# A change to a kernel

A Trainium2 kernel in raw Bass. Each change is traced through the code before it is run; then its result is given, and at the end why.

## The inputs

From the reference program:

~~~python
D_MODEL = 1024
BATCH = 1
SEQ = 256
DEPTH = 1
GRID_W = 64
CTX_LEN = 256
EPS = 1e-6
DN_HEADS = 4
DN_DK = 128
DN_DV = 128
DN_KEY = DN_HEADS * DN_DK
DN_VAL = DN_HEADS * DN_DV
DN_CONV = 3
CHUNK = 64
SC_WIDTH = 512
SC_CONV = 3
FN_GROUPS = 4
FN_GROUP_DIM = 128
FN_WIDTH = FN_GROUPS * FN_GROUP_DIM
N_BRANCH = 3
D_FF = ((8 * D_MODEL // 3 + 255) // 256) * 256
IN_SIZES = (2 * DN_KEY + DN_VAL, DN_VAL, 4 * DN_HEADS, 3 * SC_WIDTH, FN_WIDTH)
N_IN = 2 * DN_KEY + DN_VAL + DN_VAL + 4 * DN_HEADS + 3 * SC_WIDTH + FN_WIDTH
DEPTH_2 = 2
HEAD_DIM = 64
ROPE_BASE = 10000.0
CHUNK_2 = 128
D_RET = D_MODEL // 2
D_MLSTM = D_MODEL // 2
H_RET = D_RET // HEAD_DIM
H_MLSTM = D_MLSTM // HEAD_DIM
CONV_W = 3
AB_IN = 4 * D_RET + 4 * D_MLSTM + 4 * H_MLSTM
AB_SPLITS = tuple(int(s) for s in np.cumsum([D_RET] * 4 + [D_MLSTM] * 4))
H_ATTN = D_MODEL // HEAD_DIM
H_KV = 4
GQA_G = H_ATTN // H_KV
WINDOW = 128
BLK = 128
ATTN_IN = D_MODEL + 2 * H_KV * HEAD_DIM
def setup_inputs(seed=0):
    out = dict(first_inputs(seed))
    for name, value in second_inputs(seed + 1).items():
        if name != "x":
            out[name + "_2"] = value
    return out
def setup_inputs(seed=0):
    import zlib
    import numpy as np
    out = dict(_drawn_inputs(seed))
    spreads = {}
    factors = {'ctx': 12.032,
     'c_ctx': 20.693,
     'norm1_g': 6.198,
     'dn_a_log': 2.978,
     'dn_onorm_g': 35.307,
     'b_gate': 8.0,
     'norm2_g': 8.0,
     'final_g': 2.683,
     'norm_w_2': 5.555,
     'ret_norm_w_2': 8.0,
     'mlstm_conv_b_2': 64.0,
     'mlstm_norm_w_2': 46.26,
     'attn_q_norm_w_2': 21.458,
     'attn_k_norm_w_2': 8.0,
     'attn_sink_2': 8.0}
    for name, (base, spread) in spreads.items():
        noise = np.random.default_rng([zlib.crc32(name.encode()), seed]).standard_normal(out[name].shape)
        drawn = base * np.exp(spread * noise) if base else spread * noise
        out[name] = jnp.asarray(drawn.astype(out[name].dtype))
    for name, factor in factors.items():
        out[name] = (out[name] * factor).astype(out[name].dtype)
    return out
~~~

## The kernel

This version passes the check below. Parts that the changes do not touch are left out, as marked.

~~~python
import numpy as np
import concourse.bass as bass
import concourse.mybir as mybir
F32 = mybir.dt.float32
F32R = mybir.dt.float32r
ALU = mybir.AluOpType
ACT = mybir.ActivationFunctionType
AX = mybir.AxisListType
P = 128
D = 1024
KD = D // P
L = 256
T = 2 * L
CH = 128
NC = T // CH
# ... lines 16 to 37 left out
def _columns(parts):
    at, n = {}, 0
    for name, w in parts:
        at[name] = (n, n + w)
# ... lines 42 to 50 left out
ALL_POOL = ("z", "scc", "sx", "sb", "fn", "mg", "mv", "mo")
def make_plan():
    tile, chunks, entries, entry_of, fences = {}, [], [], {}, []
    def add(*key):
        tile[key] = len(tile)
# ... lines 56 to 61 left out
    def entry(words, keys):
# ... lines 63 to 67 left out
        by = 1 if keys[0][0] in ALL_POOL else len(entries) % 2
# ... lines 69 to 147 left out
    for b, (gate, y) in enumerate((("g1", "ysc"), ("g2", "yfn"))):
# ... lines 149 to 156 left out
    for s in range(NC):
        two = (2 * s, 2 * s + 1)
        for n in two:
            add("GR", n)
            add("KK", n)
        for n in two:
# ... lines 163 to 167 left out
        for lv in range(1, LV):
            for n in two:
                add("Y", n, lv)
            for n in two:
# ... lines 172 to 174 left out
            for n in two:
# ... lines 176 to 178 left out
        for n in two:
            add("W", n)
        for n in two:
            add("V", n)
        for n in two:
            if s >= 2:
                add("O", n)
        for n in two:
# ... lines 187 to 242 left out
            add("rss", i)
    split("w_mg", 0, [("mg", 0)])
    for half in range(2):
        by_token("w_abv", 2 + half, [("mv", half, c) for c in range(NC)])
    for j in range(2):
        split("w_ab", 10 + j, [("mo", 2 * j), ("mo", 2 * j + 1)])
# ... lines 249 to 268 stand in the diff
                add("MU", n)
    for n in (6, 7):
        add("MX", n)
    load("w_abo", 0, [("abo", 0), ("abo", 1)])
    mod(2)
    add("mss", 0)
# ... lines 275 to 327 left out
def build(nc, dram, out):
# ... lines 329 to 332 left out
    def sb(name, shape, at=None, dt=F32):
        n = int(np.prod(shape[1:]))
        start = words[0] if at is None else at
        assert start + n <= limit, (name, start + n, limit)
        if at is None:
            words[0] += n
        return nc.alloc_sbuf_tensor_at(name, list(shape), dt, offset=base + 4 * start)
# ... lines 340 to 353 left out
    tiny = sb("tiny", [P, 320])
# ... lines 355 to 363 left out
    h_at = words[0]
    h_hi = sb("h_hi", [P, KD, T], dt=F32R)
    h_lo = sb("h_lo", [P, KD, T], dt=F32R)
    arena = words[0]
# ... lines 368 to 377 left out
    sqh = sb("sqh", [P, KD, T], h_at)
# ... lines 379 to 399 left out
    B = {name: sb("d_" + name, [P, 2, 4, CH], a2 + 1024 * i) for i, name in enumerate(DB)}
    B["E"] = sb("d_E", [P, 2, 4, CH], arena + 8192)
    B["aT"] = sb("d_aT", [P, 2, 4, CH], spare)
# ... lines 403 to 410 left out
    GRb = sb("GRb", [P, 2, 4, CH], arena + 9216)
    St = sb("St", [P, 2, 4, P], a2 + 8192)
    ogate = sqh[:, :, 0:L]
    zsave = sb("zsave", [P, 4, L], h_at - 4096)
    RM = sb("RM", [P, T], h_at - 4096 + 1024)
    GT = sb("GT", [P, NC, P], h_at - 4096 + 1536)
# ... lines 417 to 422 left out
    lq = sb("lq", [P, 4, T], arena)
    lk = sb("lk", [P, 4, T], arena + 2048)
    vext = sb("vext", [P, NC, 4, 2, 65], arena + 8192)
    lkt = sb("lkt", [P, NC, 4, P], arena + 12288)
    gb = sb("gb", [P, 4, T], arena + 14336)
    rout = sb("rout", [P, 4, T], arena + 16384)
    mout = sb("mout", [P, 4, T], arena + 18432)
    work = arena + 20480
# ... lines 431 to 433 left out
    Wb = sb("Wb", [P, 8, P], work)
    qd = sb("qd", [P, 2, 4, P], arena + 5120)
    kd2 = sb("kd2", [P, 2, 4, P], work)
    tin2 = tiny
    rfin = sb("rfin", [P, L], arena + 21504)
    tfin = sb("tfin", [P, 64], arena + 21760)
    cfin = tiny[:, 48:56]
# ... lines 441 to 443 left out
    cy2 = sb("cy2", [P, 2, 520], work)
    rM = sb("rM", [P, T], spare)
    rAE = sb("rAE", [P, T], spare + 512)
    rNM = sb("rNM", [P, T], arena + 21504)
    Ctok = sb("Ctok", [P, NC, P], h_at + 1536)
    aR = sb("aR", [P, 2, 4, P], h_at + 2048)
    den = sb("den", [P, P], h_at + 3072)
# ... lines 451 to 464 stand in the diff
    aq = sb("aq", [P, KD, L], arena)
    ak = sb("ak", [P, 2, T], arena + 2048)
    va = sb("va", [P, NC, 2, P], arena + 8192)
    aoh = sb("aoh", [P, KD, L], h_at, F32R)
    aol = sb("aol", [P, KD, L], h_at + 2048, F32R)
    window = sb("window", [P, 4 * L], arena + 12288)
# ... lines 471 to 477 left out
    nsink = tiny[:, 128:144]
    nqnw = tiny[:, 144:145]
    rinv = sb("rinv", [P, 2, P], arena + 19456)
    otmp = sb("otmp", [P, 2, P], arena + 19456 + 2 * P)
    def K2(name):
        a, b = C2[name]
        return c2[:, a:b]
# ... lines 485 to 494 left out
    def sem(name):
        if name not in named:
            named[name] = nc.alloc_semaphore(name)
        return named[name]
    def full(eng, *key):
        eng.wait_ge(psum_full, tile[key] + 1)
    def evacuated(eng, *key):
        eng.wait_ge(bank_free[tile[key] % BANKS], tile[key] // BANKS + 1)
    def bank(*key):
        return ps[:, tile[key] % BANKS, :]
    def free(ins, *key):
        ins.then_inc(bank_free[tile[key] % BANKS], 1)
    def chunk_landed(eng, n):
        eng.wait_ge(landed[n % RAW], 16 * (n // RAW + 1))
    def entry_split(eng, e):
        eng.wait_ge(lo_ready[entries[e]["by"]], entries[e]["nth"])
# ... lines 511 to 524 left out
        def link(ins):
            own[who] += 1
            ins.then_inc(s, 1)
            eng.wait_ge(s, own[who])
        return link
    def chunk_of(s):
        return (s, (1, 0, 3, 2)[s])
    def vbf(i):
        return B["vb"][:, i].rearrange("p a b -> p (a b)")
    def softplus_act(act, link, name, r, midway=None):
        act.wait_ge(sem(name + "_x"), 1)
        link(nc.scalar.activation(r[:, 1, :], r[:, 0, :], ACT.Abs))
        nc.scalar.activation(r[:, 1, :], r[:, 1, :], ACT.Exp, scale=-1.0).then_inc(sem(name + "_e"), 1)
# ... lines 538 to 542 left out
        V = nc.vector
# ... lines 544 to 553 left out
    def scan_dve(dve, src, dst, op, start, done):
        V = nc.vector
        for d in range(2):
            rr = slice(32 * d, 32 * d + 32)
            turn = 1 if d == 0 else -1
            for c in range(NC):
                tk = slice(CH * c, CH * c + CH)
                ins = V.tensor_tensor_scan(dst[rr, tk][:, ::turn], CA("ones")[rr, :], src[rr, tk][:, ::turn], start,
# ... lines 562 to 564 left out
    HALF = (slice(0, 64), slice(64, P))
# ... lines 566 to 579 left out
    def _(sp):
# ... lines 581 to 584 left out
        for n, ch in enumerate(chunks):
# ... lines 586 to 606 left out
    def _(pool):
        link = linker(pool, "pool", pool_own)
        def lo(e):
            if entries[e]["by"]:
# ... lines 611 to 618 left out
        for s in range(NC):
            for lv in range(1, LV - 1):
                for d in range(2):
# ... lines 622 to 630 left out
                    nc.gpsimd.tensor_tensor(Xc[:, d, lv % 2], Ac[:, d],
                                            mask.unsqueeze(1).to_broadcast([P, 4, 64]),
# ... lines 633 to 637 left out
        ahead("fo0", 3 * KD - 1)
        full(pool, "fo0", 3 * KD - 1)
        nc.gpsimd.memset(vext[:, :, :, :, 64:65], 1.0).then_inc(sem("v_ones"), 1)
        ahead("rg", 0)
        ahead("rg", 3)
        full(pool, "RU", 2)
# ... lines 644 to 649 stand in the diff
    @block.tensor
    def _(pe):
        nexts = [0]
        chunk_no = [0]
        slot_no = {}
        def begin(*key):
            t = tile[key]
            assert t == nexts[0], (key, t, nexts[0])
            nexts[0] += 1
            if t >= BANKS:
                pe.wait_ge(bank_free[t % BANKS], t // BANKS)
            return ps[:, t % BANKS, :]
        def close(ins):
            ins.then_inc(psum_full, 1)
# ... lines 664 to 671 left out
        def dense(key, xh, xl, nk, cols, before=None):
# ... lines 673 to 683 left out
        def by_token(what, half):
# ... lines 685 to 688 left out
            for c in range(NC):
                b = begin(what, half, c)
                tk = slice(CH * c, CH * c + CH)
                for k in range(KD):
                    e, o = (e0, 256 * k) if k < 4 else (e1, 256 * (k - 4))
                    w = slice(o, o + 256)
                    nc.tensor.matmul(b[:, 0:256], h_hi[:, k, tk], wh[e % SPLIT][:, w], start=(k == 0), stop=False)
                    nc.tensor.matmul(b[:, 0:256], h_hi[:, k, tk], wl[e % SPLIT][:, w], start=False, stop=False)
                    ins = nc.tensor.matmul(b[:, 0:256], h_lo[:, k, tk], wh[e % SPLIT][:, w], start=False,
# ... lines 698 to 867 left out
        for s in range(NC):
            two = (2 * s, 2 * s + 1)
# ... lines 870 to 872 left out
            for n in two:
                d, c = n % 2, cs[n % 2]
                tk = slice(CH * c, CH * c + CH)
# ... lines 876 to 898 left out
            for lv in range(1, LV - 1):
# ... lines 900 to 929 left out
                for n in two:
                    if lat and lv == 1:
                        tk = slice(CH * cs[n % 2], CH * cs[n % 2] + CH)
# ... lines 933 to 943 left out
                    ins = nc.tensor.matmul(b[near, 64 * i:64 * i + 64], B["A"][far, d, i, near],
                                           B["TT"][far, d, i, far], start=True, stop=True)
# ... lines 946 to 1025 left out
        for what, src, x in (("rswq", "rq", lq), ("rswk", "rk", lk)):
            for i in range(4):
                evacuated(pe, src, i)
                b = begin(what, i)
                close(nc.tensor.matmul(b[:, 0:L], K2("swap"), x[:, i, L:T], start=True, stop=True))
        def turn(what, src):
            for c in range(NC):
                b = begin(what, c)
                for i in range(4):
                    ins = nc.tensor.transpose(b[:, P * i:P * i + P], src[:, i, CH * c:CH * c + CH], ident)
# ... lines 1036 to 1043 left out
        def scores(what, key, c):
            b = [begin(what, key, e) for e in range(2)]
            tk = slice(CH * c, CH * c + CH)
            for t in range(4):
                for e, h in enumerate(HALF):
                    ins = nc.tensor.matmul(b[e][:, P * t:P * t + P], lk[h, t, tk], lq[h, t, tk], start=True, stop=True)
                    if t == 3:
                        close(ins)
        v_head = lambda c, t, e, n=64: vext[:, c, t, e, 0:n]
        evacuated(pe, "rv", 1, NC - 1)
        for s in range(NC):
            cf, cbk = chunk_of(s)
            scores("RS", s, cf)
            if s > 0:
# ... lines 1058 to 1061 left out
                for t in range(4):
                    for h in HALF:
# ... lines 1064 to 1068 left out
            for t in range(4):
                for e, h in enumerate(HALF):
                    ins = nc.tensor.matmul(b[h, P * t:P * t + P], v_head(cf, t, e), PTr[:, 4 * e + t, :],
                                           start=(t == 0), stop=(s == 0 and t == 3), skip_group_check=True)
            if s > 0:
                for t in range(4):
                    for h in HALF:
# ... lines 1076 to 1078 left out
            if s < 3:
                pe.wait_ge(sem("r_kd"), 2 * s + 2)
                b = begin("RU", s)
                for d, c in enumerate((cf, cbk)):
                    for t in range(4):
                        for e, h in enumerate(HALF):
                            o = 256 * d + 64 * t
                            ins = nc.tensor.matmul(b[h, o:o + 64], kd2[:, d, t, h], v_head(c, t, e),
# ... lines 1087 to 1101 left out
        turn("mkt", lk)
        pe.wait_ge(sem("mrows_ready"), 1)
        b = begin("mct", 0)
        for c in range(NC):
            ins = nc.tensor.transpose(b[:, P * c:P * c + P], scr[:, 5, CH * c:CH * c + CH], ident)
        close(ins)
        evacuated(pe, "mv", 1, NC - 1)
        def spread_dens(s):
            pe.wait_ge(sem("den_inv"), s + 1)
            b = [begin("MX", 2 * s + d) for d in range(2)]
            for t in range(4):
                for d, h in enumerate(HALF):
                    ins = nc.tensor.matmul(b[d][:, P * t:P * t + P], K2("pairx")[h, P * t:P * t + P], den[h, :],
                                           start=True, stop=True)
                    if t == 3:
                        close(ins)
        def rows_of(s):
            cc = chunk_of(s)
            lines = [slice(32 * d, 32 * d + 32) for d in range(2)]
            tk = [slice(CH * c, CH * c + CH) for c in cc]
            for g in range(2):
                b = [begin("MR", 2 * s + d, g) for d in range(2)]
                for i in range(4):
                    for d, rr in enumerate(lines):
                        r = 32 * d + 2 * i + g
                        ins = nc.tensor.matmul(b[d][:, P * i:P * i + P], ident[rr, r:r + 1].to_broadcast([32, P]),
# ... lines 1128 to 1140 stand in the diff
            b = begin("MD", s)
            groups = [(d, tp, slice(64 * d + 32 * tp, 64 * d + 32 * tp + 32)) for tp in range(2) for d in range(2)]
            for i in range(4):
                for d, tp, rr in groups:
                    t, e = tp + 2 * (i // 2), i % 2
                    ins = nc.tensor.matmul(b[rr, 0:P], K2("hot")[:, 7 - 2 * t - e:39 - 2 * t - e],
                                           mprob(s, d)[:, 4 * e + t, :], start=(i == 0), stop=(s == 0 and i == 3),
                                           skip_group_check=True)
            for i in range(2 if s > 0 else 0):
                for d, tp, rr in groups:
                    t = tp + 2 * i
                    ins = nc.tensor.matmul(b[rr, 0:P], NS[:, d, t, :], mquery(s)[:, d, t, :], start=False,
                                           stop=(i == 1), skip_group_check=True)
            close(ins)
        def numerator(n, c):
            s, d = n // 2, n % 2
            b = begin("MN", n)
            for t in range(4):
                for e, h in enumerate(HALF):
                    ins = nc.tensor.matmul(b[h, P * t:P * t + P], v_head(c, t, e), mprob(s, d)[:, 4 * e + t, :],
                                           start=(t == 0), stop=(s == 0 and t == 3), skip_group_check=True)
            for t in range(4 if s > 0 else 0):
                for h in HALF:
                    ins = nc.tensor.matmul(b[h, P * t:P * t + P], CN[h, d, t, 0:64], mquery(s)[h, d, t, :],
# ... lines 1165 to 1193 stand in the diff
            mod((2, 0, 1, 0)[i])
            pe.wait_ge(sem("msq"), i + 1)
            close(nc.tensor.matmul(begin("mss", i), CA("mean_64"), msq[:, i % 2, :], start=True, stop=True))
        mod()
        for m in range(KD):
            dense(("abo", m), lambda k: rmh[:, k, :], lambda k: rml[:, k, :], KD, ALL,
# ... lines 1200 to 1210 left out
        for i in range(2):
            evacuated(pe, "ak", i)
            close(nc.tensor.matmul(begin("aksw", i)[:, 0:L], K2("swap"), ak[:, i, L:T], start=True, stop=True))
        def query_sums(i):
# ... lines 1215 to 1221 left out
            close(nc.tensor.matmul(begin("aqsw", i)[:, 0:L], K2("swap"), aq[:, i, :], start=True, stop=True))
# ... lines 1223 to 1229 left out
        for u in range(-1, 16 + 2):
            if u + 1 < 16:
# ... lines 1232 to 1236 left out
                for hf, h in enumerate(HALF):
# ... lines 1238 to 1241 left out
            if 1 <= u <= 16:
# ... lines 1243 to 1251 left out
                for hf, h in enumerate(HALF):
                    by = tin4[:, (u - 1) % 3, 4 + hf:5 + hf].to_broadcast([P, 64])
                    ins = nc.tensor.matmul(b[h, 0:P], by, ident, start=True, stop=True)
                close(ins)
            if u >= 2:
# ... lines 1257 to 1262 left out
                for c in range(NC):
                    for hf, h in enumerate(HALF):
# ... lines 1265 to 1273 left out
    def _(act):
        link = linker(act, "act", act_own)
        A = nc.scalar.activation
        eps = S("eps")
        modn = [0]
        def hi(e):
# ... lines 1280 to 1284 left out
            A(wh[e % SPLIT][:, 0:x["words"]], part(e), ACT.Copy).then_inc(hi_ready, 1)
        ahead = splitter(hi)
        def mod(count=1):
            for _ in range(count):
                n = modn[0]
                modn[0] += 1
                if n < MODS:
                    full(act, "modrow", n)
                    free(A(modrow[:, n % 2, :], bank("modrow", n)[:, 0:256], ACT.Copy), "modrow", n)
        def square(name, k, nm_res, dst=sqh):
            for r, cc in nm_res:
                ins = A(dst[:, k, cc], r[:, k, :], ACT.Square)
# ... lines 1297 to 1305 left out
        def behind(name, m, of, nm_res, dst=sqh):
# ... lines 1307 to 1319 left out
        def decay(d, n):
            if d + n == 0:
                act.wait_ge(sem("ctx2_in"), 32)
            if n < 8:
                A((Wd if d == 0 else Wb)[:, 4 * (n % 2) + n // 2, :], K2("dist_f" if d == 0 else "dist_b"), ACT.Exp,
                  scale=S("lgb")[:, 8 * d + n:8 * d + n + 1])
            else:
                A(QD[:, d, n - 8, :], K2("pos_f" if d == 0 else "pos_b"), ACT.Exp,
                  scale=S("lgp")[:, 2 * (n - 8) + d:2 * (n - 8) + d + 1])
        CT, LT = (res_c, slice(0, L)), (res_l, slice(L, T))
        def final_squares(k):
            A(sqh[:, k, L:T], res_l[:, k, :], ACT.Square)
            A(sqh[:, k, 0:L], res_l[:, k, :], ACT.Square, scale=S("fing")[:, k:k + 1]).then_inc(sem("b1_sq"), 1)
        def ffn(nm, halves, early=None, after=None):
            c0 = T - L * halves
            for g, (k0, nk) in enumerate(GROUPS):
# ... lines 1336 to 1339 left out
                for j in range(k0, k0 + nk + 1):
# ... lines 1341 to 1351 left out
                    if j > k0:
                        i = j - 1
                        evacuated(act, "fb" + nm, i)
                        A(gh[:, i - k0, c0:T], sil[:, i % 4, c0:T], ACT.Copy).then_inc(sem("g_hi" + nm), 1)
# ... lines 1356 to 1376 left out
        for m in range(13):
# ... lines 1378 to 1385 left out
            if m >= 1:
                i = m - 1
                dst = qk[:, i, :] if i < 8 else vT[:, i - 8, :]
# ... lines 1389 to 1435 left out
        A(tiny[:, 64:96].rearrange("p (c x) -> p c x", c=NC)[:, :, 4:8], GT[:, :, 32:36],
          ACT.Exp).then_inc(sem("eG"), 1)
# ... lines 1438 to 1453 left out
        for gate, off, dst in (("g1", 8, gate0), ("g2", 16, sgate)):
# ... lines 1455 to 1462 left out
        for s in range(NC):
            cs = chunk_of(s)
            lat = s >= 2
            for d in range(2):
                n = 2 * s + d
                end = CH - 1 if d == 0 else 0
# ... lines 1469 to 1475 left out
                A(tiny[:, 160 + 4 * d:164 + 4 * d], GRb[:, d, :, end], ACT.Exp).then_inc(sem("eGl"), 1)
                act.wait_ge(sem("E1"), n + 1)
                A(tiny[:, 176 + 4 * d:180 + 4 * d], tiny[:, 168 + 4 * d:172 + 4 * d], ACT.Exp)
                A(B["E"][:, d], B["E"][:, d], ACT.Exp, scale=-1.0).then_inc(sem("D"), 1)
            mod(4)
            for lv in range(1, LV):
# ... lines 1482 to 1489 left out
                if lat and lv == 1:
                    for d in range(2):
                        n = 2 * s + d
                        act.wait_ge(sem("E2"), n - 3)
                        A(B["E"][:, d], B["E"][:, d], ACT.Exp, scale=-1.0).then_inc(sem("DT"), 1)
                if lat and lv == 2:
                    for d in range(2):
                        n = 2 * s + d
                        evacuated(act, "KQ", n)
                        A(B["E"][:, d], GRb[:, d], ACT.Exp).then_inc(sem("eGR"), 1)
# ... lines 1500 to 1524 left out
        for k in range(KD):
            evacuated(act, "ydn", k)
            A(mgh[:, k, :], merged[:, k, :], ACT.Copy).then_inc(sem("mg_hi"), 1)
# ... lines 1528 to 1536 left out
        A(tfin[:], bank("ss", "b1")[:, 64:P], ACT.Identity, scale=EPS)
# ... lines 1538 to 1542 left out
        A(rfin[:], bank("sp", "b1")[:, L:T], ACT.Copy).then_inc(sem("fin_copied"), 1)
        mod(2)
        shift("b1", 2, (CT, LT))
        for what, dst, sc in (("rq", lq, 1.0), ("rk", lk, 0.125)):
            for i in range(4):
                ahead(what, i)
                full(act, what, i)
                free(A(dst[:, i, :], bank(what, i), ACT.Copy, scale=sc), what, i)
        A(tin2[:, 32:40], S("lgp"), ACT.Exp, scale=float(CH))
        act.wait_ge(sem("kdec_log"), 1)
        A(tin2[:, 0:16], tin2[:, 16:32], ACT.Exp).then_inc(sem("decays"), 1)
        def values(what):
            for half in range(2):
                for c in range(NC):
                    ahead(what, half, c)
                    full(act, what, half, c)
                    free(A(vext[:, c, 2 * half:2 * half + 2, :, 0:64],
                           bank(what, half, c)[:, 0:256].rearrange("p (t i e) -> p t i e", i=2, e=64), ACT.Copy),
                         what, half, c)
        values("rv")
        for c in range(NC):
            full(act, "rkt", c)
            free(A(lkt[:, c], bank("rkt", c).rearrange("p (t e) -> p t e", t=4), ACT.Copy), "rkt", c)
# ... lines 1566 to 1581 left out
        def conv_rows(m):
# ... lines 1583 to 1587 left out
            free(A(cb2[:, m % 3, 1:1 + 2 * (L + 1)].rearrange("p (r w) -> p r w", r=2)[:, :, 0:L],
                   bank(what, i).rearrange("p (r w) -> p r w", r=2), ACT.Copy), what, i)
        def conv_silu(m):
            dst = lq[:, m, :] if m < 4 else lk[:, m - 4, :]
            act.wait_ge(sem("mconv_sum"), m + 1)
            A(dst.rearrange("p (r w) -> p r w", r=2),
# ... lines 1594 to 1613 left out
        free(A(scr[0:64, 1, :], bank("mg", 0)[64:P, :], ACT.Copy), "mg", 0)
# ... lines 1615 to 1618 left out
        act.wait_ge(sem("rout_ready"), 4)
        for i in range(4):
            ahead("mo", i)
            full(act, "mo", i)
            free(A(gb[:, i, :], bank("mo", i), ACT.Sigmoid), "mo", i)
        for c in range(NC):
            full(act, "mkt", c)
# ... lines 1626 to 1658 stand in the diff
        ahead("abo", 0, depth=2)
        mod()
        act.wait_ge(sem("rout_ready"), 4)
        for k in range(KD):
            if k >= 4:
                act.wait_ge(sem("mout_ready"), k - 3)
            A(rmh[:, k, :], (rout if k < 4 else mout)[:, k % 4, :], ACT.Copy).then_inc(sem("rm_hi"), 1)
# ... lines 1666 to 1675 left out
        for i in range(2):
# ... lines 1677 to 1679 left out
            free(A(ak[:, i, :], bank("ak", i), ACT.Copy, scale=S("knw")), "ak", i)
        for c in range(NC):
            ahead("av", 0, c)
            full(act, "av", 0, c)
            free(A(va[:, c], bank("av", 0, c)[:, 0:256].rearrange("p (t e) -> p t e", t=2), ACT.Copy), "av", 0, c)
# ... lines 1685 to 1688 left out
        def query_root(i):
            full(act, "aqss", i)
            free(A(rq[:, i, :], bank("aqss", i)[:, 0:4], ACT.Sqrt, bias=S("eps64"), scale=64.0), "aqss", i)
        act.wait_ge(sem("neg_ready"), 1)
        for i in range(8):
# ... lines 1694 to 1698 left out
            free(A(aq[:, i, :], bank("aq", i)[:, 0:L], ACT.Copy, scale=nqnw), "aq", i)
# ... lines 1700 to 1703 left out
        for u in range(16 + 2):
            if u == 1:
                mod(3)
            if u < 16:
                t4 = tin4[:, u % 3, :]
                evacuated(act, "as", u, 1)
                for hf in range(2):
                    A(sc3[:, u % 3, hf, :], sc3[:, u % 3, hf, :], ACT.Exp, bias=t4[:, 2 + hf:3 + hf], scale=-1.0,
                      accum_out=t4[:, 4 + hf:5 + hf])
                act.wait_ge(sem("s_ready"), u + 1)
                A(t4[:, 6:8], t4[:, 8:10], ACT.Exp).then_inc(sem("e_ready"), 1)
            if 1 <= u <= 16:
                w_ = u - 1
                full(act, "pt", w_, 0)
                free(A(PTa[:, w_ % 2, 0], bank("pt", w_, 0).rearrange("p (c q) -> p c q", c=NC), ACT.Copy),
                     "pt", w_, 0)
                full(act, "rs", w_)
                free(A(rinv[:, w_ % 2, :], bank("rs", w_)[:, 0:P], ACT.Copy), "rs", w_)
            if u >= 2:
                w_ = u - 2
                evacuated(act, "ao", w_)
                A(aoh[:, w_ // 2, P * (w_ % 2):P * (w_ % 2) + P], otmp[:, w_ % 2, :],
                  ACT.Copy).then_inc(sem("ao_hi"), 1)
# ... lines 1727 to 1734 left out
    def _(dve):
        link = linker(dve, "dve", dve_own)
        V = nc.vector
        modn = [0]
        def lo(e):
            if entries[e]["by"] == 0:
# ... lines 1741 to 1745 left out
        def mod(count=1):
            for _ in range(count):
                n = modn[0]
                modn[0] += 1
                if 0 < n <= MODS:
# ... lines 1751 to 1754 left out
                    bias = S("bmod")[:, o:o + 2].unsqueeze(2).to_broadcast([P, 2, 2])
# ... lines 1756 to 1758 left out
                    if c in (7, 19):
# ... lines 1760 to 1762 left out
                        g = S("gain")[:, 8 * i:8 * i + 8].unsqueeze(2).to_broadcast([P, KD, 2])
# ... lines 1764 to 1769 left out
        def norm(name, idx, halves):
# ... lines 1771 to 1774 left out
            for k in range(KD + 1):
                if k < KD:
                    if k >= 4:
                        dve.wait_ge(sem(name + "_h"), k - 3)
                    for r, cc in halves:
                        v = 0 if r is res_l else 1
                        by = cfin[:, k:k + 1] if (name, v) == ("b1", 0) else coef[:, idx, k, v:v + 1]
# ... lines 1782 to 1892 left out
            free(V.tensor_tensor(scy[:, i, :], bank("sb", i)[:, 0:L], scy[:, i, :], ALU.mult), "sb", i)
# ... lines 1894 to 1922 left out
        for s in range(NC):
# ... lines 1924 to 1927 left out
            for d in range(2):
                n, c = 2 * s + d, cs[d]
                end = CH - 1 if d == 0 else 0
# ... lines 1931 to 1944 left out
                    ins = V.scalar_tensor_tensor(B["A"][:, d, i], bank("KK", n)[:, P * i:P * i + P], be,
                                                 B["E"][:, d, i], ALU.mult, ALU.mult)
# ... lines 1947 to 1950 left out
                    ins = V.tensor_tensor(Xc[h, d, 0], B["A"][h, d, :, h], mask, ALU.mult)
                ins.then_inc(sem("x0_ready"), 1)
                for h in HALF:
                    ins = V.tensor_copy(Ac[h, d], B["A"][h, d, :, h])
# ... lines 1955 to 2024 left out
            if lat:
                for d in range(2):
                    n, c = 2 * s + d, cs[d] - 2
                    full(dve, "O", n)
                    dst = oacc[:, :, CH * c:CH * c + CH]
# ... lines 2030 to 2046 left out
        for i in range(2):
            evacuated(dve, "oss", i)
            rr = B["kd"][:, i].rearrange("p (h a) b -> p h (a b)", h=2)
# ... lines 2050 to 2108 left out
        V.tensor_tensor(Wd[:], Wd[:], K2("keep_f").unsqueeze(1).to_broadcast([P, 8, P]), ALU.mult)
        link(V.tensor_tensor(Wb[:], Wb[:], K2("keep_b").unsqueeze(1).to_broadcast([P, 8, P]), ALU.mult))
# ... lines 2111 to 2115 left out
        for s in range(NC):
            cc = chunk_of(s)
# ... lines 2118 to 2120 left out
            for d, c in enumerate(cc):
                if s > 0:
                    V.tensor_tensor(qd[:, d], lq[:, :, CH * c:CH * c + CH], QD[:, d], ALU.mult)\
                        .then_inc(sem("r_qd"), 1)
            if s < 3:
                evacuated(dve, "rkt", NC - 1)
                for d, c in enumerate(cc):
                    kdec = tin2[:, 8 * d:8 * d + 8].unsqueeze(2).to_broadcast([P, 8, 64])
                    V.tensor_tensor(kd2[:, d].rearrange("p t (i e) -> p (t i) e", i=2),
                                    lkt[:, c].rearrange("p t (i e) -> p (t i) e", i=2), kdec,
# ... lines 2131 to 2138 left out
            for what, d in jobs:
                c = cc[d]
                full(dve, what, s)
                dst = rout[:, :, CH * c:CH * c + CH]
                src = bank(what, s).rearrange("p (t e) -> p t e", t=4)
                first = (s == 0) or (s == 2) or (s == 1 and d == 0)
                if first:
                    free(V.tensor_copy(dst, src), what, s)
                else:
                    evacuated(dve, "RO" if d == 1 else "RB", s - 1)
                    free(V.tensor_tensor(dst, dst, src, ALU.add), what, s)
# ... lines 2150 to 2185 left out
        for z in (rM, rAE):
# ... lines 2187 to 2194 left out
        link(V.memset(tin3[:, 40:42], 0.0))
        for s in range(NC):
            for d, c in enumerate(chunk_of(s)):
                rr = slice(32 * d, 32 * d + 32)
                tk = slice(CH * c, CH * c + CH)
                end = CH * c + (CH - 1 if d == 0 else 0)
                mp = tin3[rr, 40:41]
                link(V.tensor_scalar(rM[rr, tk], cmax[rr, tk], mp, None, ALU.max))
                link(V.tensor_scalar(rAE[rr, tk], rM[rr, tk], mp, -1.0, ALU.subtract, ALU.mult))
                link(V.tensor_tensor(mp, bsum[rr, end:end + 1], rM[rr, end:end + 1], ALU.add))
        V.scalar_tensor_tensor(rNM[0:64, :], bsum, -1.0, rM[0:64, :], ALU.mult, ALU.subtract)\
            .then_inc(sem("mrows_ready"), 1)
        for i in range(2, 4):
            ahead("mo", i)
        full(dve, "mkt", NC - 1)
        def outputs(s):
            for d, c in enumerate(chunk_of(s)):
                n = 2 * s + d
# ... lines 2213 to 2235 stand in the diff
                    full(dve, "MR", n, g)
                    b = bank("MR", n, g)
                    V.tensor_tensor(tin3[:, 16 + 8 * d + g:24 + 8 * d:2], Ctok[:, c, 32 * d + g:32 * d + 8:2],
                                    b.rearrange("p (h e) -> p h e", h=4)[:, :, end], ALU.subtract)
                    for i in range(4):
                        r = 32 * d + 2 * i + g
# ... lines 2242 to 2285 stand in the diff
        ahead("abo", 0, depth=2)
        mod(2)
        for k in range(KD):
            dve.wait_ge(sem("rm_hi"), k + 1)
            if k == 0:
                dve.wait_ge(sem("mout_ready"), 4)
            V.tensor_tensor(rml[:, k, :], (rout if k < 4 else mout)[:, k % 4, :], rmh[:, k, :].bitcast(F32),
                            ALU.subtract).then_inc(sem("rm_split"), 1)
        def project(what, lay, halves):
            for m in range(KD):
                ahead(what, m, depth=min(SPLIT, KD + 2 - m))
                full(dve, what, m)
                for r, cc in halves:
                    v = 0 if r is res_l else 1
                    src = bank(what, m)[:, cc] if len(halves) == 2 else bank(what, m)[:, 0:L]
# ... lines 2301 to 2311 left out
        def rotate(x, sw, z):
            t = artmp[:, z % 2, :]
            full(dve, *sw)
            link(V.tensor_tensor(t, bank(*sw)[:, 0:L], K2("rope_s"), ALU.mult))
            free(V.tensor_tensor(x, x, K2("rope_c"), ALU.mult), *sw)
# ... lines 2317 to 2337 left out
        for u in range(16 + 3):
            if u < 16:
# ... lines 2340 to 2343 left out
                for hf in range(2):
                    full(dve, "as", u, hf)
                    by = rq[:, i, 2 * (u % 2) + hf:2 * (u % 2) + hf + 1]
                    free(V.tensor_tensor_reduce(sc3[:, u % 3, hf, :], bank("as", u, hf),
                                                window[:, 512 * (u % 2):512 * (u % 2) + 512], by,
# ... lines 2349 to 2395 left out
def _constants():
# ... lines 2397 to 2447 left out
    pair, pairx = np.zeros((P, 4, P)), np.zeros((P, 4, P))
# ... lines 2449 to 2457 left out
def layout(a):
# ... lines 2459 to 2507 left out
    for z, at in enumerate((0, 64, 32, 96)):
        mg[:, at:at + 8] = ab[:, 4096 + 8 * z:4104 + 8 * z]
    at = a["attn_w_in_2"][0]
# ... lines 2511 to 2559 left out
~~~

## The check

Each version is built for the chip and then run in the instruction-level simulator with its race detector on. The run must end, and the outputs must be finite and agree with the reference within bounds. A version can fail by a data race, a semaphore race, a deadlock, NaN or inf, wrong values, a read of memory that it has not written, or a refusal by the build. The simulator fills memory that was never written with NaN and refuses most reads of bytes that still belong to an earlier tile. The race detector takes semaphore waits and drains, with what follows from them, as order. Queue order serves between TensorE's matmuls and transposes, except in the row-tile case below; on another engine it does not order a compute instruction's write after an earlier compute instruction's read, whatever the distance. It also counts as data races, when nothing orders them, two engines on one PSUM bank and 32-partition quadrant, reads included; two matmuls from different row tiles of one tiling mode into one bank and quadrant; and two Pool instructions in which different Q7 cores both read or both write the same 16 partitions, the cores being counted from each operand's start partition. A wait on an engine's compute instruction covers its earlier compute instructions. Most reads of SBUF or PSUM bytes last written under another tensor's name are refused, padding included.

## Change 1, to the kernel above

~~~diff
--- before.py
+++ after.py
@@ -249,20 +249,26 @@
     for c in range(NC):
         add("mkt", c)
     add("mct", 0)
-    for s in range(NC):
+    def front(s):
+        two = (2 * s, 2 * s + 1)
         for i in range(2):
-            for n in (2 * s, 2 * s + 1):
+            for n in two:
                 add("MR", n, i)
-        for n in (2 * s, 2 * s + 1):
-            add("MA", n)
-        for n in (2 * s, 2 * s + 1):
+        if s > 0:
+            for n in two:
+                add("MA", n)
+        for n in two:
             for i in range(2):
                 add("MS", n, i)
+    front(0)
+    for s in range(NC):
+        if s < 3:
+            front(s + 1)
+        for n in (2 * s, 2 * s + 1):
+            add("MN", n)
         if s > 0:
             for n in (2 * s - 2, 2 * s - 1):
                 add("MX", n)
-        for n in (2 * s, 2 * s + 1):
-            add("MN", n)
         add("MD", s)
         if s < 3:
             for n in (2 * s, 2 * s + 1):
@@ -451,14 +457,16 @@
     NS = sb("NS", [P, 2, 4, 32], h_at + 3072 + P)
     eN = sb("eN", [P, T], h_at + 3584)
     scr = sb("scr", [P, 6, T], arena + 18432)
-    PTm = [sb("PTm0", [P, 8, P], work), sb("PTm1", [P, 8, P], h_at + 7168)]
-    mprob = lambda s, d: PTm[d]
-    mquery = lambda s: qa
-    qa = sb("qa", [P, 2, 4, P], h_at + 4096)
+    PTm = [[sb(f"PTm{i}{d}", [P, 8, P], at) for d, at in enumerate(two)]
+           for i, two in enumerate(((work, h_at + 7168), (arena + 4096, arena + 5120)))]
+    mprob = lambda s, d: PTm[s % 2][d]
+    qa2 = [sb(f"qa{i}", [P, 2, 4, P], at) for i, at in enumerate((h_at + 4096, h_at))]
+    mquery = lambda s: qa2[s % 2]
     tin3 = tiny[:, 192:256]
     CN = sb("CN", [P, 2, 4, 65], arena + 6144)
-    kw = sb("kw", [P, 2, 4, P], h_at + 5120)
-    mraw = sb("mraw", [P, 2, 4, P], h_at + 6144)
+    kw2 = [sb(f"kw{i}", [P, 2, 4, P], at) for i, at in enumerate((h_at + 5120, arena + 7168))]
+    mback = [sb(f"mback{c}", [P, 4, P], at) for c, at in enumerate((h_at + 6656, h_at + 6144, arena + 21504, h_at + 1024))]
+    ends = tiny[:, 236:252].rearrange("p (i d t) -> p i d t", i=2, d=2)
     msq = sb("msq", [P, 2, T], spare)
     rmh = sb("rmh", [P, 8, T], arena, F32R)
     rml = sb("rml", [P, 8, T], arena + 4096, F32R)
@@ -644,6 +652,25 @@
         full(pool, "RO", 3)
         nc.gpsimd.memset(cb2[:], 0.0).then_inc(sem("cb2_zero"), 1)
         ahead("mo", 3)
+        def operands(s):
+            for d, c in enumerate(chunk_of(s)):
+                n = 2 * s + d
+                if s > 0:
+                    evacuated(pool, "MA", n)
+                    if s > 1:
+                        full(pool, "MD", s - 2)
+                    nc.gpsimd.tensor_tensor(mquery(s)[:, d], lq[:, :, CH * c:CH * c + CH], aR[:, d], ALU.mult)
+                pool.wait_ge(sem("mW"), n + 1)
+                if s > 1:
+                    full(pool, "MU", n - 4)
+                wk = tin3[:, 8 * d:8 * d + 8].unsqueeze(2).to_broadcast([P, 8, 64])
+                nc.gpsimd.tensor_tensor(kw2[s % 2][:, d].rearrange("p t (i e) -> p (t i) e", i=2),
+                                        lkt[:, c].rearrange("p t (i e) -> p (t i) e", i=2), wk,
+                                        ALU.mult).then_inc(sem("m_ops"), 1)
+        evacuated(pool, "mkt", NC - 1)
+        operands(0)
+        for s in range(1, NC):
+            operands(s)
         ahead("fo1", 3 * KD - 1)
         ahead("aq", 7)
         ahead("fo2", 3 * KD - 1)
@@ -1128,13 +1155,14 @@
                                                rM[rr, tk[d]], start=True, stop=True)
                         if i == 3:
                             close(ins)
-            b = [begin("MA", 2 * s + d) for d in range(2)]
-            for t in range(4):
-                for d, rr in enumerate(lines):
-                    ins = nc.tensor.matmul(b[d][:, P * t:P * t + P], K2("pair")[rr, P * t:P * t + P], rAE[rr, tk[d]],
-                                           start=True, stop=True)
-                    if t == 3:
-                        close(ins)
+            if s > 0:
+                b = [begin("MA", 2 * s + d) for d in range(2)]
+                for t in range(4):
+                    for d, rr in enumerate(lines):
+                        ins = nc.tensor.matmul(b[d][:, P * t:P * t + P], K2("pair")[rr, P * t:P * t + P],
+                                               rAE[rr, tk[d]], start=True, stop=True)
+                        if t == 3:
+                            close(ins)
             for d, c in enumerate(cc):
                 scores("MS", 2 * s + d, c)
         def denominators(s):
@@ -1165,29 +1193,31 @@
                                            start=False, stop=(t == 3), skip_group_check=True)
             close(ins)
         pe.wait_ge(sem("v_ones"), 1)
+        rows_of(0)
         for s in range(NC):
             cc = chunk_of(s)
-            rows_of(s)
-            if s > 0:
-                spread_dens(s - 1)
+            if s < 3:
+                rows_of(s + 1)
             for d, c in enumerate(cc):
                 n = 2 * s + d
-                evacuated(pe, "MS", n, 1)
-                pe.wait_ge(sem("m_ops"), n + 1)
+                pe.wait_ge(sem("m_prob"), n + 1)
                 if s > 0:
+                    pe.wait_ge(sem("m_ops"), n + 1)
                     evacuated(pe, "MU", n - 2)
                 numerator(n, c)
             if s > 0:
+                spread_dens(s - 1)
                 pe.wait_ge(sem("NS_ready"), 2 * s)
             denominators(s)
             if s < 3:
                 for d, c in enumerate(cc):
                     n = 2 * s + d
+                    pe.wait_ge(sem("m_ops"), n + 1)
                     b = begin("MU", n)
                     for t in range(4):
                         for e, h in enumerate(HALF):
-                            ins = nc.tensor.matmul(b[h, 65 * t:65 * t + 65], kw[:, d, t, h], v_head(c, t, e, 65),
-                                                   start=True, stop=True)
+                            ins = nc.tensor.matmul(b[h, 65 * t:65 * t + 65], kw2[s % 2][:, d, t, h],
+                                                   v_head(c, t, e, 65), start=True, stop=True)
                     close(ins)
         spread_dens(3)
         for i in range(4):
@@ -1626,33 +1656,48 @@
             free(A(lkt[:, c], bank("mkt", c).rearrange("p (t e) -> p t e", t=4), ACT.Copy), "mkt", c)
         full(act, "mct", 0)
         free(A(Ctok[:], bank("mct", 0).rearrange("p (c r) -> p c r", c=NC), ACT.Copy), "mct", 0)
-        for s in range(NC):
-            cc = chunk_of(s)
+        def front(s):
+            for d in range(2 if s > 0 else 0):
+                n = 2 * s + d
+                end = CH - 1 if d == 0 else 0
+                if s > 1:
+                    act.wait_ge(sem("m_ops"), n - 1)
+                full(act, "MA", n)
+                if s < 3:
+                    A(ends[:, s % 2, d, :], bank("MA", n).rearrange("p (t e) -> p t e", t=4)[:, :, end], ACT.Exp)
+                free(A(aR[:, d], bank("MA", n).rearrange("p (t e) -> p t e", t=4), ACT.Exp), "MA", n)
             for d in range(2):
                 n = 2 * s + d
+                evacuated(act, "MR", n, 1)
+                A(mprob(s, d)[:], mprob(s, d)[:], ACT.Exp, scale=-1.0)
                 if s > 0:
-                    evacuated(act, "MU", n - 2)
-                evacuated(act, "MR", n, 1)
-                A(PTm[d][:], PTm[d][:], ACT.Exp, scale=-1.0)
+                    act.wait_ge(sem("m_ops"), n - 1)
                 A(tin3[:, 8 * d:8 * d + 8], tin3[:, 16 + 8 * d:24 + 8 * d], ACT.Exp).then_inc(sem("mW"), 1)
-                full(act, "MA", n)
-                free(A(aR[:, d], bank("MA", n).rearrange("p (t e) -> p t e", t=4), ACT.Exp), "MA", n)
+        front(0)
+        act.wait_ge(sem("NS_zero"), 1)
+        for s in range(NC):
+            for d in range(2 if s > 0 else 0):
+                evacuated(act, "MU", 2 * s - 2 + d)
+                for e, h in enumerate(HALF):
+                    ins = A(NS[h, d].rearrange("p t c -> p (t c)")[:, e:e + 103:34], CN[h, d, :, 64], ACT.Copy)
+                ins.then_inc(sem("NS_ready"), 1)
+            if s < 3:
+                front(s + 1)
             if s == 0:
-                act.wait_ge(sem("CN_zero"), 1)
+                act.wait_ge(sem("eN_ones"), 1)
                 for g in range(4):
                     d = g // 2
                     ins = A(eN[32 * g:32 * g + 8, :], rNM[32 * d:32 * d + 8, :], ACT.Exp)
                 ins.then_inc(sem("eN_ready"), 1)
-            for d in range(2):
+            for d, c in enumerate(chunk_of(s)):
                 n = 2 * s + d
                 full(act, "MN", n)
-                if s > 0:
-                    evacuated(act, "MX", n - 2)
-                free(A(mraw[:, d], bank("MN", n).rearrange("p (t e) -> p t e", t=4), ACT.Copy), "MN", n)
+                dst = mout[:, :, CH * c:CH * c + CH] if d == 0 else mback[c][:]
+                free(A(dst, bank("MN", n).rearrange("p (t e) -> p t e", t=4), ACT.Copy), "MN", n)
             full(act, "MD", s)
             free(A(den[:], bank("MD", s)[:, 0:P], ACT.Abs), "MD", s)
         mod(2)
-        evacuated(act, "MX", 7)
+        act.wait_ge(sem("mout_sum"), 2)
         head_norm(mout, "msq", "mss", "mout_ready", range(3))
         mod()
         head_norm(mout, "msq", "mss", "mout_ready", range(3, 5))
@@ -2213,23 +2258,19 @@
                 evacuated(dve, "MN", n)
                 full(dve, "MX", n)
                 by = bank("MX", n).rearrange("p (t e) -> p t e", t=4)
-                dst = mout[:, :, CH * c:CH * c + CH]
-                if s in (0, 2):
-                    free(V.tensor_tensor(dst, mraw[:, d], by, ALU.mult), "MX", n)
-                else:
-                    link(V.tensor_tensor(mraw[:, d], mraw[:, d], by, ALU.mult))
-                    evacuated(dve, "MX", 2 * (s - 1) + 1)
-                    free(V.tensor_tensor(dst, dst, mraw[:, d], ALU.add), "MX", n)
-        V.memset(NS[:], 0.0)
-        V.memset(eN[:], 1.0)
-        V.memset(CN[:], 0.0).then_inc(sem("CN_zero"), 1)
-        evacuated(dve, "mct", 0)
-        for s in range(NC):
-            cc = chunk_of(s)
-            if s > 0:
-                full(dve, "MU", 2 * s - 1)
+                x = mout[:, :, CH * c:CH * c + CH] if d == 0 else mback[c][:]
+                free(V.tensor_tensor(x, x, by, ALU.mult), "MX", n)
+            if s % 2:
+                for d in range(2):
+                    n = 2 * s + d
+                    c = chunk_of(s)[d]
+                    evacuated(dve, "MX", n)
+                    x = mout[:, :, CH * c:CH * c + CH]
+                    ins = V.tensor_tensor(x, x, mback[c][:], ALU.add)
+                ins.then_inc(sem("mout_sum"), 1)
+        def weights(s):
             for g in range(2):
-                for d, c in enumerate(cc):
+                for d, c in enumerate(chunk_of(s)):
                     n = 2 * s + d
                     end = CH - 1 if d == 0 else 0
                     big = CA("big_b" if d == 0 else "big_f")
@@ -2242,44 +2283,56 @@
                         ins = V.scalar_tensor_tensor(mprob(s, d)[:, 4 * g + i], b[:, P * i:P * i + P],
                                                      Ctok[:, c, r:r + 1], big, ALU.subtract, ALU.max)
                     free(ins, "MR", n, g)
-            for d, c in enumerate(cc):
+        def probabilities(s):
+            for d in range(2):
                 n = 2 * s + d
                 dve.wait_ge(sem("mW"), n + 1)
                 for g in range(2):
                     full(dve, "MS", n, g)
-                    free(V.tensor_tensor(PTm[d][:, 4 * g:4 * g + 4],
-                                         bank("MS", n, g).rearrange("p (h e) -> p h e", h=4),
-                                         PTm[d][:, 4 * g:4 * g + 4], ALU.mult), "MS", n, g)
-                evacuated(dve, "MA", n)
-                V.tensor_tensor(qa[:, d], lq[:, :, CH * c:CH * c + CH], aR[:, d], ALU.mult)
-                wk = tin3[:, 8 * d:8 * d + 8].unsqueeze(2).to_broadcast([P, 8, 64])
-                V.tensor_tensor(kw[:, d].rearrange("p t (i e) -> p (t i) e", i=2),
-                                lkt[:, c].rearrange("p t (i e) -> p (t i) e", i=2), wk,
-                                ALU.mult).then_inc(sem("m_ops"), 1)
-            if s > 0:
-                outputs(s - 1)
-            if s < 3:
-                for d, c in enumerate(cc):
-                    n = 2 * s + d
-                    end = CH - 1 if d == 0 else 0
-                    full(dve, "MU", n)
+                    x = mprob(s, d)[:, 4 * g:4 * g + 4]
+                    ins = V.tensor_tensor(x, bank("MS", n, g).rearrange("p (h e) -> p h e", h=4), x, ALU.mult)
+                    free(ins, "MS", n, g)
+                evacuated(dve, "MS", n, 1)
+                V.memset(tin3[:, 42:43], 0.0).then_inc(sem("m_prob"), 1)
+        def state(s):
+            for d in range(2):
+                n = 2 * s + d
+                full(dve, "MU", n)
+                if s == 0:
+                    ins = V.tensor_copy(CN[:, d], bank("MU", n)[:, 0:260].rearrange("p (t e) -> p t e", t=4))
+                else:
+                    evacuated(dve, "MA", n)
                     for t in range(4):
-                        ins = V.scalar_tensor_tensor(CN[:, d, t], CN[:, d, t], aR[:, d, t, end:end + 1],
+                        ins = V.scalar_tensor_tensor(CN[:, d, t], CN[:, d, t], ends[:, s % 2, d, t:t + 1],
                                                      bank("MU", n)[:, 65 * t:65 * t + 65], ALU.mult, ALU.add)
-                    free(ins, "MU", n)
-                    evacuated(dve, "MU", n)
-                    for e, h in enumerate(HALF):
-                        ins = V.tensor_copy(NS[h, d].rearrange("p t c -> p (t c)")[:, e:e + 103:34], CN[h, d, :, 64])
-                    ins.then_inc(sem("NS_ready"), 1)
+                free(ins, "MU", n)
+        def divisors(s):
             if s == 0:
                 dve.wait_ge(sem("eN_ready"), 1)
                 link(V.tensor_scalar(eN[:], eN[:], S("unused"), None, ALU.max))
             evacuated(dve, "MD", s)
-            for d, c in enumerate(cc):
+            for d, c in enumerate(chunk_of(s)):
                 rr = HALF[d]
                 ins = V.tensor_tensor(den[rr, :], den[rr, :], eN[rr, CH * c:CH * c + CH], ALU.max)
             link(ins)
             V.reciprocal(den[:], den[:]).then_inc(sem("den_inv"), 1)
+        V.memset(NS[:], 0.0).then_inc(sem("NS_zero"), 1)
+        V.memset(eN[:], 1.0).then_inc(sem("eN_ones"), 1)
+        evacuated(dve, "mct", 0)
+        weights(0)
+        probabilities(0)
+        for s in range(NC):
+            if s > 0:
+                state(s - 1)
+            if s < 3:
+                weights(s + 1)
+            if s > 0:
+                divisors(s - 1)
+            if s < 3:
+                probabilities(s + 1)
+            if s > 0:
+                outputs(s - 1)
+        divisors(3)
         outputs(3)
         mod(2)
         head_gain(mout, "mss", S("mn"), "mout_ready")
~~~

### Trace

1. Hunks, in order.
- Plan: each stage's MR/MA/MS tiles go one stage ahead; MA is dropped for s = 0; MN now precedes MX.
- Layout: PTm and qa become two slots by s%2, kw becomes kw2, mraw becomes four `mback`, and `ends` is tiny 236:252.
- Pool: `operands(s)` makes qa and kw and increments m_ops.
- PE: MA is guarded, `rows_of(s + 1)` runs early, and m_prob and m_ops are separate waits.
- Act: `front(s)`, NS copies (NS_ready), and MN copied to mout or mback.
- DVE: split into weights, probabilities, state, divisors and outputs.

2. Does the PE begin tiles in plan order? Number MR(0,0) as 0. Stage 0 front is 0..7. Front 1: MR 8..11, MA 12-13, MS 14..17. Then MN0,1 18-19, MD0 20, MU0,1 21-22. Front 2: 23..32, MN2,3 33-34, MX0,1 35-36, MD1 37, MU2,3 38-39. Front 3: 40..49, MN 50-51, MX2,3 52-53, MD2 54, MU4,5 55-56. Last: MN 57-58, MX4,5 59-60, MD3 61, MX6,7 62-63. The PE runs `rows_of(s + 1)`, `numerator` twice, `spread_dens(s - 1)`, `denominators(s)`, then MU. The orders agree, so the `begin` assertion holds.

3. Can eight banks deadlock? Tile t needs t-8 freed; the common offset is irrelevant. MA2 (12) needs MS(0,0), freed by `probabilities(0)`, which needs mW from `front(0)`. MS(3,0) (16) needs tile 8, freed by `weights(1)`, which runs before `probabilities(1)`. MD0 (20) and MU0 (21) need MA2 and MA3, freed in Act's `front(1)` before it waits for MN0. MU1 (22) needs MS(2,0), freed by `probabilities(1)` in DVE's trip 0.

4. Middle trip: MR(5,1) and MA4 (26, 27) need MN0, MN1 from Act trip 0. MA5 needs MD0, Act trip 0. MS 29-30 need MU0,1, freed by `state(0)`, DVE's first work in trip 1. MS 31-32 need `weights(2)`, next on DVE. MX0 (35) needs MA4 from `front(2)` and den_inv 1 from `divisors(0)`, issued before `probabilities(2)`. MD1 (37) needs MS(4,0), whose probabilities need mW 5 from `front(2)`; that front needs m_ops 3, met by `operands(1)`. No ring.

5. Last trips: MR(7,1) (43) and MA6 (44) need MX0, MX1 from `outputs(0)`, the end of DVE trip 1, reachable by step 4. MX2 needs MA6 from `front(3)`. MX5 (60) needs MX2 from `outputs(1)`. MD3 needs MX3 and NS_ready 6 from Act trip 3 after `state(2)`. MX7 (63) needs MU4, freed by `state(2)`. All are reached.

6. Is a probability tile overwritten too early? `weights(2)` writes PTm[0], read by MN0,1 and MD0. `state(0)` earlier waited for MU1, which the PE issues after MD0; matmuls complete in program order by the Trainium skill's TensorE page. `weights(3)` follows `state(1)` likewise. Closed.

7. Is aR overwritten while Pool reads it? `front(2)` waits m_ops 3 and 4 for n = 4, 5; these mark the kw of n = 2, 3, later on Pool than the qa that reads aR. Weights `tin3[:, 8 * d:8 * d + 8]` take the same `n - 1` wait for s > 0, so the kw of n-2 has finished. The logs in tin3 16:32 are rewritten by `weights(s + 1)` only after `probabilities(s)` waited mW for both d.

8. qa2 and kw2 reuse: `full(pool, "MD", s - 2)` at s = 3 names MD1, the last reader of qa2[1]. `full(pool, "MU", n - 4)` at n = 4 names MU0, the reader of kw2[0]. At s = 3 kw2[1] gets an unused product; the PE waits m_ops 8 before MN7, so this write precedes the later rml writes over arena+7168. Pool's operands are all SBUF and start at partition 0, so a core meets only its own sixteen partitions.

9. State: `state(0)` copies 260 columns, replacing the removed CN memset. The PE reads CN first for MN2 after `evacuated(pe, "MU", n - 2)`. `state(1)` reads its own earlier CN: MU2 is closed after MN2, which waited MU0's evacuation, so a semaphore orders the reread. Act's read of CN for NS precedes NS_ready 2, which MD1 waits for, and MU2 follows MD1, so the rewrite is ordered too.

10. Is NS rewritten under MD? Act writes it after MU(2s-2+d) is evacuated, and that MU follows MD(s-1). The first write follows NS_zero. The Act slice e:e+103:34 gives four elements, matching `CN[h, d, :, 64]`.

11. `ends`: s = 1 writes slot 1, s = 2 slot 0, each once. `state` waits for MA's evacuation, posted by the later aR instruction, so it covers `ends`. tin3[42] is word 234, outside 236:252. Any other users of tiny 236:252 would be in lines that are left out.

12. Space in words from h_at: qa2[1] 0..1024, mback3 to 1536, Ctok to 2048, aR to 3072, den 3072..3200, NS to 3456, eN 3584..4096, qa2[0] to 5120, kw2[0] to 6144, mback1 to 6656, mback0 to 7168, PTm01 to 8192. Disjoint. In the arena PTm1 fills 4096..6144, CN 6144..6664, kw2[1] 7168..8192, and vext starts at 8192. Who used the arena slots before is partly left out; what prints there (qd) is retention's and dead.

13. mback2 shares arena+21504 with rNM. Is rNM still read? Act reads it in trip 0 and writes mback2 at s = 3. eN_ready goes to `divisors(0)`, then den_inv, the PE's MX0 and later MN7, for which Act waits. Ordered. mout lies over scr rows 0-3; scr's printed readers finish before mrows_ready and mct.

14. Outputs: d = 1 chunks for s = 0..3 are 1, 0, 3, 2. At s = 1 the sums are mout[1] + mback1 and mout[0] + mback0, all scaled by then. The waits on MX2 and MX3 cover DVE's earlier products. At s = 3 come chunks 3 and 2. mout_sum reaches 2, which Act awaits before `head_norm`.

15. den: Act overwrites it after MD(s), which follows MX(s-1) on the PE. m_prob's memset comes after a self-wait on the last MS product and is counted once per n. Each new semaphore name has one incrementing engine.

16. Weighing: no fault follows from the printed lines. The riskiest new access is `weights(s + 1)` overwriting a PTm slot the PE read two stages earlier; `full(dve, "MU", n)` in `state` closes it. What remains are unseen uses of the arena and tiny words. The forecast is a pass.

Verdict before the run: it passes the check (chance of passing: 82 in 100).

### Result

The version passed the check.

## Why change 1 passed

A near version failed with a data race:

~~~text
RaceCondition: Serialization hazard (Pool instruction with Q7 core 4 reading SBUF partitions 64-79 then Pool instruction with Q7 core 0 reading SBUF partitions 64-79): the earlier instruction is Pool instruction #152 and engine Pool is only synchronized with Pool instructions through #148 when the current instruction issues; two Q7 cores both reading, or both writing, the same 16 SBUF partitions at the same time can corrupt data and hang the Pool engine (seen on trn2 hardware). Make the Pool engine wait for the earlier instruction's completion before it issues the current one.
Earlier instruction:
[cut]
~~~

From that version to this one:

~~~diff
--- before.py
+++ after.py
@@ -653,9 +653,4 @@
         nc.gpsimd.memset(cb2[:], 0.0).then_inc(sem("cb2_zero"), 1)
         ahead("mo", 3)
-        def normaliser(s, d):
-            evacuated(pool, "MU", 2 * s + d)
-            for e, h in enumerate(HALF):
-                ins = nc.gpsimd.tensor_copy(NS[h, d].rearrange("p t c -> p (t c)")[:, e:e + 103:34], CN[h, d, :, 64])
-            ins.then_inc(sem("NS_ready"), 1)
         def operands(s):
             for d, c in enumerate(chunk_of(s)):
@@ -674,13 +669,7 @@
                                         ALU.mult).then_inc(sem("m_ops"), 1)
         evacuated(pool, "mkt", NC - 1)
-        pool.wait_ge(sem("NS_zero"), 1)
         operands(0)
-        for s in range(NC - 1):
-            if s > 0:
-                for d in range(2):
-                    normaliser(s - 1, d)
-            operands(s + 1)
-        for d in range(2):
-            normaliser(2, d)
+        for s in range(1, NC):
+            operands(s)
         ahead("fo1", 3 * KD - 1)
         ahead("aq", 7)
@@ -1686,5 +1675,11 @@
                 A(tin3[:, 8 * d:8 * d + 8], tin3[:, 16 + 8 * d:24 + 8 * d], ACT.Exp).then_inc(sem("mW"), 1)
         front(0)
+        act.wait_ge(sem("NS_zero"), 1)
         for s in range(NC):
+            for d in range(2 if s > 0 else 0):
+                evacuated(act, "MU", 2 * s - 2 + d)
+                for e, h in enumerate(HALF):
+                    ins = A(NS[h, d].rearrange("p t c -> p (t c)")[:, e:e + 103:34], CN[h, d, :, 64], ACT.Copy)
+                ins.then_inc(sem("NS_ready"), 1)
             if s < 3:
                 front(s + 1)
@@ -1703,5 +1698,5 @@
             free(A(den[:], bank("MD", s)[:, 0:P], ACT.Abs), "MD", s)
         mod(2)
-        evacuated(act, "MX", 7)
+        act.wait_ge(sem("mout_sum"), 2)
         head_norm(mout, "msq", "mss", "mout_ready", range(3))
         mod()
~~~

The version holds where it could most easily break on the Pool queue. Both products in `operands(s)` use `mquery(s)[:, d]`, `lq[:, :, ...]`, `aR[:, d]`, `kw2[s % 2][:, d]`, `lkt[:, c]` and `wk`, all starting at partition 0. Each Q7 core therefore meets the same 16 partitions in every one of them.

The near version also made Pool run `nc.gpsimd.tensor_copy(NS[h, d]..., CN[h, d, :, 64])` for both entries of `HALF`. With `h` at `slice(64, P)`, the cores are counted from partition 64, so core 0 reads partitions 64-79. An instruction starting at partition 0 reads them with core 4. The message reports that pair, with the earlier one being instruction #152 and Pool synchronized only through #148. It does not name the code lines. The later one is likely the second-half copy in `normaliser`, and the earlier one likely a product in `operands`.

The rule comes from the message. The Trainium skill's GPSIMD page adds that consecutive Pool instructions are not a barrier between cores.

Here the copies run on Act, `ins = A(NS[h, d]...`, after `evacuated(act, "MU", 2 * s - 2 + d)` and `act.wait_ge(sem("NS_zero"), 1)`. The PE's NS read waits for `NS_ready`. Whether the passing version is clean on a chip is not run.

The trace in hindsight. The forecast was right. Step 8 carries the point that the near version's failure tests: Pool's operands "start at partition 0, so a core meets only its own sixteen partitions". Steps 9 and 10 close the copies moved to Act: CN and NS are ordered through the MU evacuation, `NS_ready` and the MD tiles. Recounted, the tile numbers 0 to 63, the semaphore values and the word ranges agree with the code. Step 16 ranked the reuse of the PTm slot as the riskiest access, which is also closed by `full(dve, "MU", n)`, but the near run failed at Pool's core mapping. Steps 11 and 12 left any other uses of tiny words 236 to 252 and the arena's earlier users to unseen lines; the pass settles these for the simulator only.

To carry over. When elementwise work is moved to or from Pool, compare the start partitions of its operands with those of neighbouring Pool instructions: a half-range copy starting at partition 64 beside a full-range one puts two cores on the same 16 partitions unless Pool waits for the earlier instruction's completion.
